# A change to a kernel

A Trainium2 kernel in Tile. Each change is traced through the code before it is run; then its result is given, and at the end why.

## The inputs

From the reference program:

~~~python
D_MODEL = 1024
BATCH = 1
SEQ = 256
DEPTH = 2
NSA_HEADS = 8
NSA_GROUPS = 2
NSA_HPG = NSA_HEADS // NSA_GROUPS
NSA_DK = 64
NSA_DV = 64
CMP_BLOCK = 32
CMP_STRIDE = 16
SLC_BLOCK = 64
N_SELECT = 16
WINDOW = 512
MLA_HEADS = 8
MLA_NOPE = 64
MLA_ROPE = 32
MLA_V = 64
MLA_Q_RANK = 384
MLA_KV_RANK = 256
ROPE_THETA = 10000.0
D_FF = 2816
N_MOD = 9
Q_BLOCK = 128
NORM_EPS = 1e-6
IN_SPLITS = (
    NSA_HEADS * NSA_DK,
    NSA_GROUPS * NSA_DK,
    NSA_GROUPS * NSA_DV,
    NSA_GROUPS * NSA_DK,
    NSA_GROUPS * NSA_DV,
    NSA_GROUPS * NSA_DK,
    NSA_GROUPS * NSA_DV,
    3 * NSA_HEADS,
    MLA_Q_RANK,
    MLA_KV_RANK,
    MLA_ROPE,
    2 * D_MODEL,
)
IN_TOTAL = sum(IN_SPLITS)
kernel_name = "hybrid_nsa_mla_macaron_adaln"
_drawn_inputs = setup_inputs
def setup_inputs(seed: int = 0) -> dict:
    key = jax.random.key(seed)
    keys = iter(jax.random.split(key, 40))
    nrm = lambda shape, s: jax.random.normal(next(keys), shape, jnp.float32) * s
    L, D = DEPTH, D_MODEL
    return {
        "x": nrm((BATCH, SEQ, D), 1.0),
        "c": nrm((BATCH, D), 1.0),
        "w_ada": nrm((L, D, N_MOD * D), D ** -0.5),
        "b_ada": nrm((L, N_MOD * D), 0.02),
        "ffn1_gate": nrm((L, D, D_FF), D ** -0.5),
        "ffn1_up": nrm((L, D, D_FF), D ** -0.5),
        "ffn1_down": nrm((L, D_FF, D), D_FF ** -0.5),
        "ffn2_gate": nrm((L, D, D_FF), D ** -0.5),
        "ffn2_up": nrm((L, D, D_FF), D ** -0.5),
        "ffn2_down": nrm((L, D_FF, D), D_FF ** -0.5),
        "w_in": nrm((L, D, IN_TOTAL), D ** -0.5),
        "cmpk_w1": nrm((L, CMP_BLOCK * NSA_DK, NSA_DK), (CMP_BLOCK * NSA_DK) ** -0.5),
        "cmpk_w2": nrm((L, NSA_DK, NSA_DK), NSA_DK ** -0.5),
        "cmpk_pe": nrm((L, CMP_BLOCK, NSA_DK), 0.5),
        "cmpv_w1": nrm((L, CMP_BLOCK * NSA_DV, NSA_DV), (CMP_BLOCK * NSA_DV) ** -0.5),
        "cmpv_w2": nrm((L, NSA_DV, NSA_DV), NSA_DV ** -0.5),
        "cmpv_pe": nrm((L, CMP_BLOCK, NSA_DV), 0.5),
        "mla_q_norm": 1.0 + nrm((L, MLA_Q_RANK), 0.02),
        "mla_w_uq": nrm((L, MLA_Q_RANK, MLA_HEADS * (MLA_NOPE + MLA_ROPE)), MLA_Q_RANK ** -0.5),
        "mla_kv_norm": 1.0 + nrm((L, MLA_KV_RANK), 0.02),
        "mla_w_uk": nrm((L, MLA_KV_RANK, MLA_HEADS * MLA_NOPE), MLA_KV_RANK ** -0.5),
        "mla_w_uv": nrm((L, MLA_KV_RANK, MLA_HEADS * MLA_V), MLA_KV_RANK ** -0.5),
        "w_branch_a": nrm((L, NSA_HEADS * NSA_DV, D), (NSA_HEADS * NSA_DV) ** -0.5),
        "w_branch_b": nrm((L, MLA_HEADS * MLA_V, D), (MLA_HEADS * MLA_V) ** -0.5),
        "w_out": nrm((L, D, D), D ** -0.5),
        "final_norm": 1.0 + nrm((D,), 0.02),
    }
def setup_inputs(seed=0):
    import zlib
    import numpy as np
    out = dict(_drawn_inputs(seed))
    spreads = {}
    factors = {'cmpk_pe': 4.887, 'mla_q_norm': 8.0, 'mla_kv_norm': 8.0, 'final_norm': 2.798}
    for name, (base, spread) in spreads.items():
        noise = np.random.default_rng([zlib.crc32(name.encode()), seed]).standard_normal(out[name].shape)
        drawn = base * np.exp(spread * noise) if base else spread * noise
        out[name] = __import__('jax').numpy.asarray(drawn.astype(out[name].dtype))
    for name, factor in factors.items():
        out[name] = (out[name] * factor).astype(out[name].dtype)
    return out
~~~

## The kernel

This version passes the check below. Parts that the changes do not touch are left out, as marked.

~~~python
import numpy as np
import concourse.bass as bass
import concourse.tile as tile
from concourse import mybir
from concourse.masks import make_identity
from concourse._compat import with_exitstack
F32 = mybir.dt.float32
F32R = mybir.dt.float32r
AF = mybir.ActivationFunctionType
ALU = mybir.AluOpType
AX = mybir.AxisListType
P = 128
D = 1024
KD = D // P
S = 256
NH = S // P
DEPTH = 2
FF = 2816
KF = FF // P
NMOD = 9
EPS = 1e-6
H = 8
NEG = 1.0e33
SLOPES = [2.0 ** (-8.0 * (h + 1) / H) for h in range(H)]
TAB_D, TAB_M, TAB_C, TAB_T, TAB_COS, TAB_SIN, TAB_BD, TAB_SL, TAB_Q, TAB_COL, TAB_END = (
    0, 256, 512, 768, 1024, 1088, 1152, 1160, 1168, 1172, 1204)
def shape_tables():
    f = np.float32
    tab = np.zeros((P, TAB_END), f)
# ... lines 30 to 38 left out
    for hf in range(NH):
# ... lines 40 to 56 left out
    tab[:, TAB_COS:TAB_COS + 64] = cs.reshape(P, 64)
    tab[:, TAB_SIN:TAB_SIN + 64] = sn.reshape(P, 64)
    hh = np.arange(P)[:, None] // 16
    tab[:, TAB_BD:TAB_BD + H] = np.where(hh == np.arange(H)[None, :], f(0.5), f(0))
    tab[:, TAB_SL:TAB_SL + H] = slopes[None, :]
    tab[:64, TAB_Q:TAB_Q + 4] = f(-0.125) / slopes[None, :4]
    tab[64:, TAB_Q:TAB_Q + 4] = f(-0.125) / slopes[None, 4:]
    tab[:, TAB_COL:TAB_COL + 32] = (np.arange(P)[:, None] % 32 == np.arange(32)[None, :]).astype(f)
    return tab
@with_exitstack
def hybrid_trunk(ctx, tc, t, out):
    nc = tc.nc
    PSUM = bass.MemoryType.PSUM
    const = ctx.enter_context(tc.tile_pool(name="const", bufs=1))
    raws = ctx.enter_context(tc.tile_pool(name="raws", bufs=4))
    wsp = ctx.enter_context(tc.tile_pool(name="wsp", bufs=4))
    EXTRA = 3
    DELAY = (3, 4)
    keep = ctx.enter_context(tc.tile_pool(name="keep", bufs=1))
    scr = ctx.enter_context(tc.tile_pool(name="scr", bufs=3))
    small = ctx.enter_context(tc.tile_pool(name="small", bufs=4))
    psum = ctx.enter_context(tc.tile_pool(name="psum", bufs=3, space=PSUM))
    bank_pools = [psum]
    bank_count = [0]
    def mmps():
        bank_count[0] += 1
        return bank_pools[bank_count[0] % len(bank_pools)].tile([P, 512], F32, name="mm", tag="mm")
    def trps():
        return psum.tile([P, 512], F32, name="tr", tag="tr", bufs=2)
    def mm(o, a, b, start, stop):
        nc.tensor.matmul(o, a, b, start=start, stop=stop)
    def tr(o, a):
        nc.tensor.transpose(o, a, ident)
    ident = const.tile([P, P], F32, name="ident")
    make_identity(nc, ident)
    ones = const.tile([P, P], F32, name="ones")
    nc.gpsimd.memset(ones, 1.0)
    c_in = const.tile([P, KD], F32, name="c_in")
    nc.scalar.dma_start(c_in, t["c"].rearrange("o (p j) -> (o p) j", p=P))
    tab = const.tile([P, TAB_END], F32, name="tab")
    nc.scalar.dma_start(tab[:, TAB_COL:TAB_END], t["tab"][:, TAB_COL:TAB_END])
    binit = const.tile([P, 512], F32, name="binit")
    nc.gpsimd.memset(binit, 0.0)
    cact = const.tile([P, KD], F32, name="cact")
    nc.scalar.activation(cact, c_in, AF.Silu)
    x = keep.tile([P, NH, D], F32, name="x")
    colmask = tab[:, TAB_COL:TAB_COL + 32]
    def raw_tile():
        return raws.tile([P, 2048], F32, name="raw", tag="raw")
# ... lines 106 to 108 left out
    POOL_KINDS = "coqt"
    def pool_unit(pool):
        return (pool.tile([P, 1024], F32R, name="whi", tag="whi"),
                pool.tile([P, 1024], F32R, name="wlo", tag="wlo"))
    unit_alloc["w"] = lambda: pool_unit(wsp)
    def split_unit(src, dims, perm=None, kind=None):
# ... lines 115 to 122 left out
        hv = hi[:, :n].rearrange(pat, **kw)
        lv = lo[:, :n].rearrange(pat, **kw)
        pairs = [(hv, lv, src)] if perm is None else perm(hv, lv, src)
        for a, b, s in pairs:
            nc.scalar.activation(a, s, AF.Copy)
            eng = nc.gpsimd if kind in POOL_KINDS else nc.vector
            eng.tensor_tensor(b, s, a.bitcast(F32), ALU.subtract)
        return hv, lv
    mods = {}
    def column_sums(ps, vec, a, start, stop):
        av = a.rearrange("p (j i r) -> p j i r", j=4, i=4)
        for i in range(4):
            mm(ps[32 * i:32 * i + 32, :P].rearrange("p (j r) -> p j r", j=4), vec, av[:, :, i, :], start, stop)
    def pick_columns(ps):
        m = small.tile([P, 4, 32], F32, name="mcol", tag="mcol", bufs=1)
        nc.vector.tensor_tensor(m, ps[:, :P].rearrange("p (j r) -> p j r", j=4),
                                colmask[:, None, :].to_broadcast([P, 4, 32]), ALU.mult)
        cs = small.tile([P, 4], F32, name="cs", tag="cs", bufs=2)
        nc.vector.tensor_reduce(cs, m, AX.X, ALU.add)
        return cs
    def add_bias(l, ch, n, cs):
        if (l, ch) not in mods:
            mods[l, ch] = small.tile([P, KD], F32, name="col", tag="col", bufs=8)
        nc.vector.scalar_tensor_tensor(mods[l, ch][:, n * 4:n * 4 + 4], cs, 1.0 if ch in (1, 4, 7) else 0.0,
                                       bcols[:, l, ch * 8 + n * 4:ch * 8 + n * 4 + 4], ALU.add, ALU.add)
    def first_columns():
        cb = scr.tile([P, KD, 32], F32, name="cb", tag="rtmp", bufs=2)
        nc.vector.tensor_copy(cb, cact[:, :, None].to_broadcast([P, KD, 32]))
        wv = t["w_ada"][0].rearrange("(p j) n -> p j n", p=P)
        for n in range(2):
            for ch in (1, 0):
                n0 = ch * D + n * 512
                ps = trps()
                for j in range(0, KD, 4):
                    r = raw_tile()
                    rv = r.rearrange("p (j n) -> p j n", j=4)
                    nc.sync.dma_start(rv, wv[:, j:j + 4, n0:n0 + 512])
                    for jj in range(4):
                        column_sums(ps, cb[:, j + jj, :], rv[:, jj, :], j + jj == 0, j + jj == KD - 1)
                add_bias(0, ch, n, pick_columns(ps))
    def ada_half(l, ch, n):
        acc = keep.tile([P, 512], F32, name="acc", tag="acc", bufs=2)
        row = ch in (2, 5, 8)
        n0 = ch * D + n * 512
        wv = t["w_ada"][l].rearrange("(p j) n -> p j n", p=P)
        if row:
            nc.scalar.dma_start(binit[0:1, :], t["b_ada"][l:l + 1, n0:n0 + 512])
        for j in range(0, KD, 4):
            r = raw_tile()
            rv = r.rearrange("p (j n) -> p j n", j=4)
            nc.sync.dma_start(rv, wv[:, j:j + 4, n0:n0 + 512])
            for jj in range(4):
                cj = cact[:, j + jj:j + jj + 1]
                if j + jj == 0 and not row:
                    nc.vector.tensor_scalar_mul(acc, rv[:, jj, :], cj)
                else:
                    nc.vector.scalar_tensor_tensor(acc, rv[:, jj, :], cj, binit if j + jj == 0 else acc,
                                                   ALU.mult, ALU.add)
            yield
        if row:
            if n == 0:
                mods[l, ch] = keep.tile([P, D], F32, name="g", tag="g", bufs=2)
            ps = trps()
            mm(ps, ones, acc, True, True)
            nc.scalar.activation(mods[l, ch][:, n * 512:(n + 1) * 512], ps, AF.Copy, scale=1.0 if ch == 5 else 0.5)
        else:
            ps = trps()
            column_sums(ps, ones[:, :32], acc, True, True)
            cs = pick_columns(ps)
            add_bias(l, ch, n, cs)
    ada_gen = [None]
    def ada_load(chunks):
        def g():
            for l, ch, n in chunks:
                yield from ada_half(l, ch, n)
        ada_gen[0] = g()
    def ada_step(n=1):
        for _ in range(n):
            if ada_gen[0] is not None:
                try:
                    next(ada_gen[0])
                except StopIteration:
                    ada_gen[0] = None
    def ada_flush():
        while ada_gen[0] is not None:
            ada_step()
    def rstd_of(sumsq, n, w):
        v = small.tile([P, w], F32, name="var", tag="var%d" % w)
        nc.vector.tensor_scalar(v, sumsq, 1.0 / n, EPS, ALU.mult, ALU.add)
        sd = small.tile([P, w], F32, name="sd", tag="sd%d" % w)
        nc.scalar.activation(sd, v, AF.Sqrt)
        r = small.tile([P, w], F32, name="rstd", tag="rstd%d" % w)
        nc.vector.reciprocal(r, sd)
        a = small.tile([P, w], F32, name="nw", tag="nw%d" % w)
# ... lines 217 to 222 left out
    def square_chunk(hf, c):
        if c == 0:
            ssq[hf] = small.tile([P, 4], F32, name="ss", tag="ss")
        junk = scr.tile([P, 512], F32, name="junk", tag="junk", bufs=1)
        ss = ssq[hf]
        nc.scalar.activation(junk, x[:, hf, c * 512:(c + 1) * 512], AF.Square, accum_out=ss[:, c:c + 1])
        if c == 0:
            nc.vector.tensor_scalar(ss[:, 2:3], ss[:, 0:1], 1.0 / D, EPS, ALU.mult, ALU.add)
            nc.scalar.activation(ss[:, 3:4], ss[:, 2:3], AF.Sqrt)
    def half_rstd(hf):
        ss = ssq[hf]
        w = small.tile([P, 4], F32, name="rs", tag="rs")
        v, sd, r, a = (w[:, i:i + 1] for i in range(4))
        nc.vector.scalar_tensor_tensor(v, ss[:, 1:2], 1.0 / D, ss[:, 2:3], ALU.mult, ALU.add)
        nc.scalar.activation(sd, v, AF.Sqrt)
        nc.vector.reciprocal(r, sd)
        nc.vector.scalar_tensor_tensor(a, v, r, r, ALU.mult, ALU.mult)
        nc.vector.tensor_scalar(a, a, -0.5, 1.5, ALU.mult, ALU.add)
        return r, a
    def norm_mod(hf, uhi, ulo, sc, sh):
        r, a = half_rstd(hf)
        xn = scr.tile([P, D], F32, name="xn", tag="s4")
        for b in range(2):
            nc.vector.tensor_scalar(xn[:, b * 512:(b + 1) * 512], x[:, hf, b * 512:(b + 1) * 512], r, a,
                                    ALU.mult, ALU.mult)
        def rest():
            uf = scr.tile([P, KD, P], F32, name="uf", tag="s4")
            for b in range(2):
                ps = trps()
                for i in range(4):
                    tr(ps[:, i * P:(i + 1) * P], xn[:, (b * 4 + i) * P:(b * 4 + i + 1) * P])
                for i in range(4):
                    k = b * 4 + i
                    if i % 2 == 1:
                        nc.scalar.activation(uf[:, k, :], ps[:, i * P:(i + 1) * P], AF.Identity,
                                             scale=sc[:, k:k + 1], bias=sh[:, k:k + 1])
                    else:
                        nc.vector.tensor_scalar(uf[:, k, :], ps[:, i * P:(i + 1) * P],
                                                sc[:, k:k + 1], sh[:, k:k + 1], ALU.mult, ALU.add)
                o = slice(hf * P, (hf + 1) * P)
                nc.scalar.activation(uhi[:, b * 4:b * 4 + 4, o], uf[:, b * 4:b * 4 + 4, :], AF.Copy)
                nc.vector.tensor_tensor(ulo[:, b * 4:b * 4 + 4, o], uf[:, b * 4:b * 4 + 4, :],
                                        uhi[:, b * 4:b * 4 + 4, o].bitcast(F32), ALU.subtract)
        return rest
    pending = []
    def tick():
        for p in list(pending):
            p[0] -= 1
            if p[0] <= 0:
                pending.remove(p)
                p[1]()
    def flush(ps):
        for p in list(ps):
            if p in pending:
                pending.remove(p)
                p[1]()
    def new_u():
        uhi = keep.tile([P, KD, S], F32R, name="uhi", tag="uhi")
        ulo = keep.tile([P, KD, S], F32R, name="ulo", tag="ulo")
        return uhi, ulo
    def ktiles(a):
        return [a[:, k] for k in range(a.shape[1])]
    def xs_gemm(units, shi, slo, n, evac, tail, post=None):
        xs_group([(units, n, evac, tail)], shi, slo, post)
    def xs_group(gemms, shi, slo, post=None):
        rest = []
        for units, n, evac, tail in gemms:
            ps = [mmps(), mmps()]
            nk = sum(len(u[1]) for u in units)
            done = [0, 0]
            def part(hf, hv, lv, ks, ps=ps, nk=nk, done=done, n=n):
                o = slice(hf * P, (hf + 1) * P)
                for i, k in enumerate(ks):
                    first = done[hf] == 0
                    done[hf] += 1
                    mm(ps[hf][:, :n], shi[k][:, o], hv[:, i, :], first, False)
                    mm(ps[hf][:, :n], shi[k][:, o], lv[:, i, :], False, False)
                    mm(ps[hf][:, :n], slo[k][:, o], hv[:, i, :], False, done[hf] == nk)
            n0 = len(units) - tail
            for f, ks in units[:n0]:
                hv, lv = f()
                for hf in range(NH):
                    part(hf, hv, lv, ks)
            rest.append((part, [(f(), ks) for f, ks in units[n0:]], evac, ps))
        old = list(pending)
        for hf in range(NH):
            if hf == 1:
                flush(old)
            for part, us, evac, ps in rest:
                for (hv, lv), ks in us:
                    part(hf, hv, lv, ks)
                    tick()
                evac(hf, ps[hf])
            if post is not None:
                flush(pending)
                post(hf)
    def stream_units(wv, nk, n, kper, uper, ada_every=0, kinds=None):
        units = []
        state = {}
        for k0 in range(0, nk, uper):
            def f(k0=k0):
                r0 = k0 // kper * kper
                if r0 not in state:
                    kk = min(kper, nk - r0)
                    r = raw_tile()
                    rv = r[:, :kk * n].rearrange("p (k n) -> p k n", k=kk)
                    nc.sync.dma_start(rv, wv[:, r0:r0 + kk, :])
                    state.clear()
                    state[r0] = rv
                    if ada_every:
                        ada_step(ada_every)
                u = min(uper, nk - k0)
                return split_unit(state[r0][:, k0 - r0:k0 - r0 + u, :], [u, n],
                                  kind=kinds[k0 // uper] if kinds else None)
            units.append((f, list(range(k0, min(k0 + uper, nk)))))
        return units
    def ws_tile(ps, hv, lv, mhi, mlo, nk):
        for k in range(nk):
            mm(ps, hv[:, k, :], mhi[:, k, :], k == 0, False)
            mm(ps, hv[:, k, :], mlo[:, k, :], False, False)
            mm(ps, lv[:, k, :], mhi[:, k, :], False, k == nk - 1)
    def add_residual(hf, c, ps, g):
        sl = slice(c * 512, (c + 1) * 512)
        tmp = scr.tile([P, 512], F32, name="rtmp", tag="rtmp", bufs=2)
        nc.vector.tensor_tensor(tmp, ps, g[:, sl], ALU.mult)
        nc.vector.tensor_tensor(x[:, hf, sl], x[:, hf, sl], tmp, ALU.add)
        square_chunk(hf, c)
    def ffn(l, which, uhi, ulo, ada_plan, post):
        wg = t["ffn%d_gate" % which][l].rearrange("(k p) n -> p k n", p=P)
        wu = t["ffn%d_up" % which][l].rearrange("(k p) n -> p k n", p=P)
        wd = t["ffn%d_down" % which][l].rearrange("(k p) n -> p k n", p=P)
        gch = 2 if which == 1 else 8
        with tc.tile_pool(name="ffn", bufs=1) as fp, tc.tile_pool(name="fu", bufs=EXTRA) as fu, \
                tc.tile_pool(name="fps", bufs=3, space=PSUM) as fps:
            hhi = fp.tile([P, KF, S], F32R, name="hhi")
            hlo = fp.tile([P, KF, S], F32R, name="hlo")
            unit_kinds[:] = ["w"] * 4 + ["f"] * EXTRA
            unit_alloc["f"] = lambda: pool_unit(fu)
            bank_pools[:] = [psum, fps]
            ada_load(ada_plan)
            gp = []
            def evac_up(hf, ps):
                sg = fp.tile([P, 512], F32, name="sgx", tag="sgx", bufs=2)
                nc.scalar.activation(sg, gp[hf], AF.Silu)
                nc.vector.tensor_tensor(sg, ps, sg, ALU.mult)
                pt = trps()
                for i in range(4):
                    tr(pt[:, i * P:(i + 1) * P], sg[:, i * P:(i + 1) * P])
                pv = pt.rearrange("p (k n) -> p k n", k=4)
                o = slice(hf * P, (hf + 1) * P)
                nc.scalar.activation(hhi[:, 0:4, o], pv, AF.Copy)
                nc.vector.tensor_tensor(hlo[:, 0:4, o], pv, hhi[:, 0:4, o].bitcast(F32), ALU.subtract)
            xs_group([(stream_units(wg[:, :, :512], KD, 512, 4, 2), 512, lambda hf, ps: gp.append(ps), 4),
                      (stream_units(wu[:, :, :512], KD, 512, 4, 2), 512, evac_up, 4)], ktiles(uhi), ktiles(ulo))
            for grp in range(2, KF // 2):
                rg, ru = raw_tile(), raw_tile()
                rgv = rg.rearrange("p (k n) -> p k n", k=KD)
                ruv = ru.rearrange("p (k n) -> p k n", k=KD)
                nc.sync.dma_start(rgv, wg[:, :, grp * 256:(grp + 1) * 256])
                nc.sync.dma_start(ruv, wu[:, :, grp * 256:(grp + 1) * 256])
                ada_step(1 + grp % 2)
                for i in range(2):
                    f = grp * 2 + i
                    ps = mmps()
                    hv, lv = split_unit(rgv[:, :, i * P:(i + 1) * P], [KD, P])
                    ws_tile(ps[:, :256], hv, lv, uhi, ulo, KD)
                    hv, lv = split_unit(ruv[:, :, i * P:(i + 1) * P], [KD, P])
                    ws_tile(ps[:, 256:], hv, lv, uhi, ulo, KD)
                    sg = fp.tile([P, S], F32, name="sg", tag="sg", bufs=2)
                    nc.scalar.activation(sg, ps[:, :256], AF.Silu)
                    hf32 = fp.tile([P, S], F32, name="hf32", tag="hf32", bufs=2)
                    nc.vector.tensor_tensor(hf32, ps[:, 256:], sg, ALU.mult)
                    nc.scalar.activation(hhi[:, f, :], hf32, AF.Copy)
                    nc.vector.tensor_tensor(hlo[:, f, :], hf32, hhi[:, f, :].bitcast(F32), ALU.subtract)
            for c in range(2):
                units = stream_units(wd[:, :, c * 512:(c + 1) * 512], KF, 512, 4, 2, 1 - c)
                def evac(hf, ps, c=c):
                    add_residual(hf, c, ps, mods[l, gch])
                if c == 1:
                    ada_flush()
                xs_gemm(units, ktiles(hhi), ktiles(hlo), 512, evac, 6 if c else 0, post if c else None)
            unit_kinds[:] = ["w"]
            bank_pools[:] = [psum]
    def token_mix(l, uhi, ulo, ada_plan, post):
        uhk, ulk = ktiles(uhi), ktiles(ulo)
        w_in = t["w_in"][l].rearrange("(k p) n -> p k n", p=P)
        with tc.tile_pool(name="tm", bufs=1) as tp, tc.tile_pool(name="aps", bufs=2, space=PSUM) as aps:
            def sps():
                return aps.tile([P, 512], F32, name="sc", tag="sc")
            def ops_():
                return aps.tile([P, 512], F32, name="po", tag="po", bufs=1)
            ada_load(ada_plan)
            sig = tp.tile([P, NH, 2 * D], F32, name="sig", tag="sig")
            unit_alloc["c"] = lambda: tuple(tp.tile([P, 1024], F32R, name="ux%d" % i, tag="cT%d" % i) for i in range(2))
            unit_alloc["o"] = lambda: tuple(tp.tile([P, 1024], F32R, name="uo%d" % i, tag="oa%d" % i) for i in range(2))
            unit_alloc["t"] = lambda: tuple(tp.tile([P, 1024], F32R, name="ut%d" % i, tag="t" + "AB"[i])
                                            for i in range(2))
            def qa_unit():
                u = tp.tile([P, 2, 1024], F32R, name="uq", tag="qa")
                return u[:, 0], u[:, 1]
            unit_alloc["q"] = qa_unit
            def merge_spec(c, kinds=None):
                def evac(hf, ps):
                    nc.scalar.activation(sig[:, hf, c * 512:(c + 1) * 512], ps, AF.Tanh, scale=0.5)
                return (stream_units(w_in[:, :, 1976 + c * 512:1976 + (c + 1) * 512], KD, 512, 4, 2, 0, kinds),
                        512, evac, 4)
            xs_group([merge_spec(0, "wwww"), merge_spec(1, "coqt")], uhk, ulk)
            gate = tp.tile([P, NH, 24], F32, name="gate")
            cqs = scr.tile([P, NH, 384], F32, name="cqs", tag="s4")
            cks = scr.tile([P, NH, 288], F32, name="cks", tag="s4")
            lss = tp.tile([P, 4], F32, name="lss")
            def evac_cq(hf, ps):
                nc.scalar.activation(gate[:, hf, :], ps[:, :24], AF.Tanh, scale=0.5)
                nc.vector.tensor_scalar(gate[:, hf, :], gate[:, hf, :], 0.5, 0.5, ALU.mult, ALU.add)
                nc.vector.tensor_copy(cqs[:, hf, :], ps[:, 24:408])
                junk = scr.tile([P, 512], F32, name="junk", tag="junk", bufs=1)
                nc.scalar.activation(junk[:, :384], ps[:, 24:408], AF.Square, scale=(256.0 / 384.0) ** 0.5,
                                     accum_out=lss[:, hf:hf + 1])
            def evac_ck(hf, ps):
                nc.vector.tensor_copy(cks[:, hf, :], ps[:, :288])
                junk = scr.tile([P, 512], F32, name="junk", tag="junk", bufs=1)
                nc.scalar.activation(junk[:, :256], ps[:, :256], AF.Square, accum_out=lss[:, 2 + hf:3 + hf])
            xs_gemm(stream_units(w_in[:, :, 1280:1688], KD, 408, 4, 2, 1), uhk, ulk, 408, evac_cq, 0)
            xs_gemm(stream_units(w_in[:, :, 1688:1976], KD, 288, 4, 2, 1), uhk, ulk, 288, evac_ck, 0)
            lr = rstd_of(lss, 256, 4)
            for hf in range(NH):
                nc.vector.tensor_scalar_mul(cqs[:, hf, :], cqs[:, hf, :], lr[:, hf:hf + 1])
                nc.vector.tensor_scalar_mul(cks[:, hf, :256], cks[:, hf, :256], lr[:, 2 + hf:3 + hf])
            win2 = scr.tile([P, 2, 16, 2, 15], F32, name="win", tag="s4")
            win = [win2[:, i] for i in range(2)]
            r = raw_tile()
            rv = r.rearrange("p (k n) -> p k n", k=KD)
            nc.sync.dma_start(rv, w_in[:, :, 512:768])
            ada_step()
            for i in range(2):
                hv, lv = split_unit(rv[:, :, i * P:(i + 1) * P], [KD, P])
                ps = mmps()
                ws_tile(ps[:, :256], hv, lv, uhi, ulo, KD)
                pv = ps[:, :256].rearrange("p (n s j) -> p j s n", s=8, j=2)
                for g in range(2):
                    for jj in range(2):
                        for a in range(2):
                            c0 = pe_col(l, i) + 8 * a
                            nc.vector.tensor_tensor(
                                win[i][jj * 64:(jj + 1) * 64, 8 * a:8 * a + 8, g, :],
                                pv[g * 64:(g + 1) * 64, jj, :, a:a + 15],
                                cols[jj * 64:(jj + 1) * 64, c0:c0 + 8][:, :, None].to_broadcast([64, 8, 15]),
                                ALU.add)
            qT = tp.tile([P, 4, S], F32, name="qT", tag="tA")
            for pp in range(2):
                r = raw_tile()
                rv = r.rearrange("p (k g n) -> p k g n", k=KD, g=2)
                for g in range(2):
                    nc.sync.dma_start(rv[:, :, g, :], w_in[:, :, g * 256 + pp * 128:g * 256 + pp * 128 + 128])
                ada_step()
                for i in range(2):
                    def perm(hv, lv, src, i=i):
                        return [(hv[:, :, g * 64:(g + 1) * 64], lv[:, :, g * 64:(g + 1) * 64],
                                 rv[:, :, g, i * 64:(i + 1) * 64]) for g in range(2)]
                    hv, lv = split_unit(None, [KD, P], perm)
                    ps = mmps()
                    ws_tile(ps[:, :256], hv, lv, uhi, ulo, KD)
                    ti = TAB_Q + pp * 2 + i
                    nc.scalar.activation(qT[:, pp * 2 + i, :], ps[:, :256], AF.Copy, scale=tab[:, ti:ti + 1])
            cT = [tp.tile([P, 5, S], F32R, name="cT%d" % i, tag="cT%d" % i) for i in range(2)]
            for j in range(5):
                ps = trps()
                src = cqs if j < 3 else cks
                jj = j if j < 3 else j - 3
                for hf in range(NH):
                    tr(ps[:, hf * P:(hf + 1) * P], src[:, hf, jj * P:(jj + 1) * P])
                cc = cols[:, norm_col(l, j):norm_col(l, j) + 1]
                nc.scalar.activation(cT[0][:, j, :], ps[:, :S], AF.Copy, scale=cc)
                nc.vector.scalar_tensor_tensor(cT[1][:, j, :], ps[:, :S], cc, cT[0][:, j, :].bitcast(F32),
                                               ALU.mult, ALU.subtract)
            rc = raw_tile()
            w1 = rc.rearrange("p (i s n) -> p i s n", i=2, s=16)
            for i, nm in enumerate(("cmpk_w1", "cmpv_w1")):
                nc.sync.dma_start(w1[:, i], t[nm][l].rearrange("(s p) n -> p s n", p=P))
            w2 = tp.tile([64, 2, 64], F32, name="w2")
            for i, nm in enumerate(("cmpk_w2", "cmpv_w2")):
                nc.sync.dma_start(w2[:, i, :], t[nm][l])
            ps = trps()
            for i in range(2):
                for s in range(16):
                    mm(ps[:64, i * 30:i * 30 + 30], w1[:, i, s, :], win[i][:, s].rearrange("p g n -> p (g n)"),
                       s == 0, s == 15)
            hx = tp.tile([64, 60], F32, name="hx")
            nc.vector.tensor_copy(hx, ps[:64, :60])
            hq = tp.tile([64, 60], F32, name="hq")
# ... lines 513 to 515 left out
            ht = tp.tile([64, 60], F32, name="ht")
            nc.scalar.activation(ht, hq, AF.Tanh, scale=float(np.sqrt(2.0 / np.pi)))
            hid = tp.tile([64, 2, 2, 15], F32, name="hid")
            nc.vector.scalar_tensor_tensor(hid.rearrange("p a b c -> p (a b c)"), ht, 1.0, hx, ALU.add, ALU.mult)
            kv = tp.tile([P, 2, 512], F32, name="kv", tag="tB")
# ... lines 521 to 539 left out
            def evac_v(hf, ps):
                nc.scalar.activation(vt[:, hf].rearrange("p a b -> p (a b)"), ps[:, :256], AF.Copy)
            xs_gemm(units, uhk, ulk, 256, evac_v, 0)
            kcT = tp.tile([P, 2, 16], F32, name="kcT")
# ... lines 544 to 549 left out
            hrep = tp.tile([64, H, 16], F32, name="hrep")
# ... lines 551 to 556 left out
            vrep = tp.tile([P, 64], F32, name="vrep")
            nc.vector.tensor_copy(vrep, ps[:, :64])
            vbd = tp.tile([P, 4, 2, 64], F32, name="vbd")
# ... lines 560 to 568 left out
            vm = tp.tile([P, NH, 512], F32, name="vm")
            def evac_vm(hf, ps):
                nc.scalar.activation(vm[:, hf, :], ps, AF.Copy)
            xs_gemm([(lambda: split_unit(rvv, [2, 512]), [0, 1])], ktiles(cT[0])[3:], ktiles(cT[1])[3:], 512, evac_vm, 0)
            kr = scr.tile([P, NH, P], F32, name="kr", tag="junk", bufs=1)
            nc.gpsimd.memset(kr, 0.0)
            k2 = tp.tile([P, NH, 32], F32, name="k2")
# ... lines 576 to 585 left out
            krT = scr.tile([P, S], F32, name="krT", tag="rtmp", bufs=2)
# ... lines 587 to 590 left out
            qall = tp.tile([P, H, S], F32, name="qall", tag="qa")
            kall = tp.tile([P, H, S], F32, name="kall", tag="ka")
            def latent_operands(j):
# ... lines 594 to 597 left out
                rv = uq_raw[-1]
                def perm(hv, lv, src):
                    o = []
                    for h in range(2):
                        s = rv[:, :, j % 2 * 2 + h, :]
                        o.append((hv[:, :, h, 0:96], lv[:, :, h, 0:96], s))
                        o.append((hv[:, :, h, 96:112], lv[:, :, h, 96:112], s[:, :, 80:96]))
                        o.append((hv[:, :, h, 112:128], lv[:, :, h, 112:128], s[:, :, 64:80]))
                    return o
# ... lines 607 to 621 left out
            pcT = tp.tile([P, S], F32, name="pcT")
            pst = trps()
            for hf in range(NH):
                sc = tp.tile([P, H, 16], F32, name="sc", tag="sc", bufs=2)
# ... lines 626 to 634 left out
                m = small.tile([P, H], F32, name="mc", tag="mc")
# ... lines 636 to 641 left out
                sm = small.tile([P, H], F32, name="smc", tag="smc")
# ... lines 643 to 649 left out
            oT = {"a": [tp.tile([P, 4, S], F32R, name="oa%d" % i, tag="oa%d" % i) for i in range(2)]}
            def finish(ps, b, i):
                nc.scalar.activation(oT[b][0][:, i, :], ps[:, :S], AF.Copy)
                nc.vector.tensor_tensor(oT[b][1][:, i, :], ps[:, :S], oT[b][0][:, i, :].bitcast(F32), ALU.subtract)
            def softmax(s, pv, dist, slope, gcol):
                parts = s.shape[1]
                m = small.tile([P, parts], F32, name="m", tag="m%d" % parts)
                sm = small.tile([P, parts], F32, name="sm", tag="sm%d" % parts)
# ... lines 658 to 668 left out
            def nsa_pair(i):
                po = ops_()
                for g in range(2):
# ... lines 672 to 674 left out
                    for hf in range(NH):
# ... lines 676 to 679 left out
                        s = tp.tile([P, 512], F32, name="s", tag="s", bufs=3)
# ... lines 681 to 684 left out
                    for a in range(2):
# ... lines 686 to 689 left out
                        pT = tp.tile([P, 384], F32, name="pT", tag="pT", bufs=2)
# ... lines 691 to 698 left out
            def mla_pair(j, qa, ka):
                po = ops_()
                for hh in range(2):
# ... lines 702 to 704 left out
                    for hf in range(NH):
# ... lines 706 to 708 left out
                        s = tp.tile([P, 512], F32, name="s", tag="s", bufs=3)
# ... lines 710 to 715 left out
                    pT = tp.tile([P, 384], F32, name="pT", tag="pT", bufs=2)
# ... lines 717 to 724 left out
            oT["b"] = [tp.tile([P, 4, S], F32R, name="ob%d" % i, tag="t" + "AB"[i]) for i in range(2)]
            for j in range(4):
                mla_pair(j, *ops[j])
            y = [scr.tile([P, D], F32, name="y%d" % hf, tag="s4") for hf in range(NH)]
# ... lines 729 to 739 left out
                def evac_a(hf, ps, c=c):
                    co = slice(c * 512, (c + 1) * 512)
                    nc.vector.scalar_tensor_tensor(y[hf][:, co], sig[:, hf, co], 1.0, ps, ALU.add, ALU.mult)
                xs_gemm(ua, ktiles(oT["a"][0]), ktiles(oT["a"][1]), 512, evac_a, 2)
            for c in range(2):
                co = slice(c * 512, (c + 1) * 512)
                if c == 0:
                    yt = [tp.tile([P, 4, S], F32R, name="yt%d" % i, tag="oa%d" % i) for i in range(2)]
                else:
                    yk = tp.tile([P, 2, 4, S], F32R, name="yk", tag="ka")
# ... lines 750 to 752 left out
                def evac_b(hf, ps, c=c, yt=yt):
                    co = slice(c * 512, (c + 1) * 512)
                    tmp = scr.tile([P, 512], F32, name="rtmp", tag="rtmp", bufs=2)
# ... lines 756 to 769 left out
            def sig_units():
                u = tp.tile([P, 4, 1024], F32R, name="us", tag="sig")
                return [(u[:, 0], u[:, 1]), (u[:, 2], u[:, 3])]
            su = []
            def sig_unit():
                if not su:
                    su.extend(sig_units())
                return su.pop(0)
            unit_alloc["s"] = sig_unit
            def out_spec(c, kinds):
                return (stream_units(wo[:, :, c * 512:(c + 1) * 512], KD, 512, 4, 2, 1, kinds), 512,
                        lambda hf, ps: add_residual(hf, c, ps, mods[l, 5]), 4)
            ada_flush()
            xs_group([out_spec(0, "wwww"), out_spec(1, "cqss")], yhi, ylo, post)
    def pe_col(l, i):
        return l * 32 + i * 16
    def norm_col(l, j):
        return 64 + l * 5 + j
    HALVES = lambda l, *chs: [(l, ch, n) for ch in chs for n in range(2)]
    for hf in range(NH):
        nc.sync.dma_start(x[:, hf, :], t["x"][0, hf * P:(hf + 1) * P, :])
    brows = scr.tile([72, DEPTH, P], F32, name="brows", tag="rtmp", bufs=2)
    nc.scalar.dma_start(brows, t["b_ada"].rearrange("l (a b) -> a l b", b=P))
    bcols = const.tile([P, DEPTH, 72], F32, name="bcols")
    pst = trps()
    for l in range(DEPTH):
        nc.tensor.transpose(pst[:, l * 72:(l + 1) * 72], brows[:, l, :], ident[:72, :72])
    nc.scalar.copy(bcols.rearrange("p l a -> p (l a)"), pst[:, :144])
    first_columns()
    rows = scr.tile([16, 4, DEPTH, P], F32, name="rows", tag="s4")
    for i, nm in enumerate(("cmpk_pe", "cmpv_pe")):
        nc.scalar.dma_start(rows[:, i], t[nm].rearrange("l (s j) d -> s l (j d)", j=2))
    nc.scalar.dma_start(rows[:3, 2], t["mla_q_norm"].rearrange("l (a b) -> a l b", b=P))
    nc.scalar.dma_start(rows[:2, 3], t["mla_kv_norm"].rearrange("l (a b) -> a l b", b=P))
    nc.scalar.dma_start(tab[:, :TAB_COL], t["tab"][:, :TAB_COL])
    cols = const.tile([P, 74], F32, name="cols")
    pst = trps()
    for l in range(DEPTH):
        for i, c0, n in ((0, pe_col(l, 0), 16), (1, pe_col(l, 1), 16), (2, norm_col(l, 0), 3), (3, norm_col(l, 3), 2)):
            nc.tensor.transpose(pst[:, c0:c0 + n], rows[:n, i, l, :], ident[:n, :n])
    nc.scalar.copy(cols, pst[:, :74])
    for hf in range(NH):
        for c in range(2):
            square_chunk(hf, c)
    def start_norm(l, sub):
        u = new_u()
        def post(hf):
            pending.append([DELAY[hf], norm_mod(hf, u[0], u[1], mods[l, 3 * sub + 1], mods[l, 3 * sub])])
        return u, post
    def final_norm(hf):
        if hf == 0:
            fnorm[0] = scr.tile([P, D], F32, name="fnorm", tag="s4")
            nc.scalar.dma_start(fnorm[0], t["final_norm"].rearrange("(o n) -> o n", o=1).to_broadcast([P, D]))
        r, a = half_rstd(hf)
        nc.vector.tensor_tensor(r, r, a, ALU.mult)
        o = scr.tile([P, D], F32, name="fin", tag="s4")
        for c in range(2):
            co = slice(c * 512, (c + 1) * 512)
            nc.vector.scalar_tensor_tensor(o[:, co], x[:, hf, co], r, fnorm[0][:, co], ALU.mult, ALU.mult)
            nc.sync.dma_start(out[0, hf * P:(hf + 1) * P, co], o[:, co])
    fnorm = [None]
    subs = [(l, sub) for l in range(DEPTH) for sub in range(3)]
    nxt, post = start_norm(*subs[0])
    for hf in range(NH):
        post(hf)
        flush(pending)
    for i, (l, sub) in enumerate(subs):
        u = nxt
        if i + 1 < len(subs):
            state = {}
            def post(hf, state=state, ls=subs[i + 1]):
                if hf == 0:
                    state["u"], state["post"] = start_norm(*ls)
                state["post"](hf)
        else:
            post = final_norm
        if sub == 0:
            ffn(l, 1, u[0], u[1], HALVES(l, 2, 3, 4, 5, 6) if l == 0 else HALVES(l, 2, 5, 6, 7), post)
        elif sub == 1:
            token_mix(l, u[0], u[1], HALVES(l, 7) if l == 0 else [], post)
        else:
            ffn(l, 2, u[0], u[1], HALVES(l, 8) + (HALVES(l + 1, 0, 1, 3, 4) if l + 1 < DEPTH else []), post)
        if i + 1 < len(subs):
            nxt = state["u"]
_INS = ["x", "c", "w_ada", "b_ada", "ffn1_gate", "ffn1_up", "ffn1_down", "ffn2_gate", "ffn2_up", "ffn2_down",
        "w_in", "cmpk_w1", "cmpk_w2", "cmpk_pe", "cmpv_w1", "cmpv_w2", "cmpv_pe", "mla_q_norm", "mla_w_uq",
        "mla_kv_norm", "mla_w_uk", "mla_w_uv", "w_branch_a", "w_branch_b", "w_out", "final_norm"]
def kernel(**inputs):
    import concourse.bacc as bacc
# ... lines 859 to 861 left out
    for name in _INS + ["tab"]:
        a = shape_tables() if name == "tab" else np.ascontiguousarray(np.asarray(inputs[name]))
        arrays["in_" + name] = a
        t[name] = nc.dram_tensor("in_" + name, a.shape, mybir.dt.from_np(a.dtype), kind="ExternalInput").ap()
    out = nc.dram_tensor("out_0_dram", (1, S, D), F32, kind="ExternalOutput").ap()
# ... lines 867 to 871 left out
~~~

## The check

Each version is built for the chip and then run in the instruction-level simulator with its race detector on. The run must end, and the outputs must be finite and agree with the reference within bounds. A version can fail by a data race, a semaphore race, a deadlock, NaN or inf, wrong values, a read of memory that it has not written, or a refusal by the build. The simulator fills memory that was never written with NaN and refuses most reads of bytes that still belong to an earlier tile. Tile gives a tile its slot at its first write; tiles of one tag take their slots in the order in which the code first writes them, while other ready work may be reordered; a deadlock over slots is found when the kernel is built.

## Change 1, to the kernel above

~~~diff
--- before.py
+++ after.py
@@ -73,7 +73,7 @@
     EXTRA = 3
     DELAY = (3, 4)
     keep = ctx.enter_context(tc.tile_pool(name="keep", bufs=1))
-    scr = ctx.enter_context(tc.tile_pool(name="scr", bufs=3))
+    scr = ctx.enter_context(tc.tile_pool(name="scr", bufs=2))
     small = ctx.enter_context(tc.tile_pool(name="small", bufs=4))
     psum = ctx.enter_context(tc.tile_pool(name="psum", bufs=3, space=PSUM))
     bank_pools = [psum]
@@ -145,21 +145,22 @@
             mods[l, ch] = small.tile([P, KD], F32, name="col", tag="col", bufs=8)
         nc.vector.scalar_tensor_tensor(mods[l, ch][:, n * 4:n * 4 + 4], cs, 1.0 if ch in (1, 4, 7) else 0.0,
                                        bcols[:, l, ch * 8 + n * 4:ch * 8 + n * 4 + 4], ALU.add, ALU.add)
-    def first_columns():
-        cb = scr.tile([P, KD, 32], F32, name="cb", tag="rtmp", bufs=2)
-        nc.vector.tensor_copy(cb, cact[:, :, None].to_broadcast([P, KD, 32]))
+    def first_columns(n):
+        if n == 0:
+            cb[0] = const.tile([P, KD, 32], F32, name="cb")
+            nc.vector.tensor_copy(cb[0], cact[:, :, None].to_broadcast([P, KD, 32]))
         wv = t["w_ada"][0].rearrange("(p j) n -> p j n", p=P)
-        for n in range(2):
-            for ch in (1, 0):
-                n0 = ch * D + n * 512
-                ps = trps()
-                for j in range(0, KD, 4):
-                    r = raw_tile()
-                    rv = r.rearrange("p (j n) -> p j n", j=4)
-                    nc.sync.dma_start(rv, wv[:, j:j + 4, n0:n0 + 512])
-                    for jj in range(4):
-                        column_sums(ps, cb[:, j + jj, :], rv[:, jj, :], j + jj == 0, j + jj == KD - 1)
-                add_bias(0, ch, n, pick_columns(ps))
+        for ch in (1, 0):
+            n0 = ch * D + n * 512
+            ps = trps()
+            for j in range(0, KD, 4):
+                r = raw_tile()
+                rv = r.rearrange("p (j n) -> p j n", j=4)
+                nc.sync.dma_start(rv, wv[:, j:j + 4, n0:n0 + 512])
+                for jj in range(4):
+                    column_sums(ps, cb[0][:, j + jj, :], rv[:, jj, :], j + jj == 0, j + jj == KD - 1)
+            add_bias(0, ch, n, pick_columns(ps))
+    cb = [None]
     def ada_half(l, ch, n):
         acc = keep.tile([P, 512], F32, name="acc", tag="acc", bufs=2)
         row = ch in (2, 5, 8)
@@ -245,26 +246,27 @@
         for b in range(2):
             nc.vector.tensor_scalar(xn[:, b * 512:(b + 1) * 512], x[:, hf, b * 512:(b + 1) * 512], r, a,
                                     ALU.mult, ALU.mult)
-        def rest():
-            uf = scr.tile([P, KD, P], F32, name="uf", tag="s4")
-            for b in range(2):
+        def rest(bs=(0, 1)):
+            for b in bs:
+                uf = scr.tile([P, 4, P], F32, name="uf", tag="uf", bufs=2)
                 ps = trps()
                 for i in range(4):
                     tr(ps[:, i * P:(i + 1) * P], xn[:, (b * 4 + i) * P:(b * 4 + i + 1) * P])
                 for i in range(4):
                     k = b * 4 + i
                     if i % 2 == 1:
-                        nc.scalar.activation(uf[:, k, :], ps[:, i * P:(i + 1) * P], AF.Identity,
+                        nc.scalar.activation(uf[:, i, :], ps[:, i * P:(i + 1) * P], AF.Identity,
                                              scale=sc[:, k:k + 1], bias=sh[:, k:k + 1])
                     else:
-                        nc.vector.tensor_scalar(uf[:, k, :], ps[:, i * P:(i + 1) * P],
+                        nc.vector.tensor_scalar(uf[:, i, :], ps[:, i * P:(i + 1) * P],
                                                 sc[:, k:k + 1], sh[:, k:k + 1], ALU.mult, ALU.add)
                 o = slice(hf * P, (hf + 1) * P)
-                nc.scalar.activation(uhi[:, b * 4:b * 4 + 4, o], uf[:, b * 4:b * 4 + 4, :], AF.Copy)
-                nc.vector.tensor_tensor(ulo[:, b * 4:b * 4 + 4, o], uf[:, b * 4:b * 4 + 4, :],
+                nc.scalar.activation(uhi[:, b * 4:b * 4 + 4, o], uf, AF.Copy)
+                nc.vector.tensor_tensor(ulo[:, b * 4:b * 4 + 4, o], uf,
                                         uhi[:, b * 4:b * 4 + 4, o].bitcast(F32), ALU.subtract)
         return rest
     pending = []
+    cols = [None]
     def tick():
         for p in list(pending):
             p[0] -= 1
@@ -284,8 +286,8 @@
         return [a[:, k] for k in range(a.shape[1])]
     def xs_gemm(units, shi, slo, n, evac, tail, post=None):
         xs_group([(units, n, evac, tail)], shi, slo, post)
-    def xs_group(gemms, shi, slo, post=None):
-        rest = []
+    def xs_group(gemms, shi, slo, post=None, mid=None):
+        rest, first = [], []
         for units, n, evac, tail in gemms:
             ps = [mmps(), mmps()]
             nk = sum(len(u[1]) for u in units)
@@ -303,7 +305,16 @@
                 hv, lv = f()
                 for hf in range(NH):
                     part(hf, hv, lv, ks)
-            rest.append((part, [(f(), ks) for f, ks in units[n0:]], evac, ps))
+            h0 = n0 + (tail // 2 if mid else 0)
+            first.append((part, [(f(), ks) for f, ks in units[n0:h0]]))
+            rest.append((part, [(f if mid else f(), ks) for f, ks in units[h0:]], evac, ps))
+        if mid:
+            for hf in range(NH):
+                for part, us in first:
+                    for (hv, lv), ks in us:
+                        part(hf, hv, lv, ks)
+            mid()
+            rest = [(part, [(f(), ks) for f, ks in us], evac, ps) for part, us, evac, ps in rest]
         old = list(pending)
         for hf in range(NH):
             if hf == 1:
@@ -347,7 +358,7 @@
         nc.vector.tensor_tensor(tmp, ps, g[:, sl], ALU.mult)
         nc.vector.tensor_tensor(x[:, hf, sl], x[:, hf, sl], tmp, ALU.add)
         square_chunk(hf, c)
-    def ffn(l, which, uhi, ulo, ada_plan, post):
+    def ffn(l, which, uhi, ulo, ada_plan, post, mid=None):
         wg = t["ffn%d_gate" % which][l].rearrange("(k p) n -> p k n", p=P)
         wu = t["ffn%d_up" % which][l].rearrange("(k p) n -> p k n", p=P)
         wd = t["ffn%d_down" % which][l].rearrange("(k p) n -> p k n", p=P)
@@ -373,7 +384,7 @@
                 nc.scalar.activation(hhi[:, 0:4, o], pv, AF.Copy)
                 nc.vector.tensor_tensor(hlo[:, 0:4, o], pv, hhi[:, 0:4, o].bitcast(F32), ALU.subtract)
             xs_group([(stream_units(wg[:, :, :512], KD, 512, 4, 2), 512, lambda hf, ps: gp.append(ps), 4),
-                      (stream_units(wu[:, :, :512], KD, 512, 4, 2), 512, evac_up, 4)], ktiles(uhi), ktiles(ulo))
+                      (stream_units(wu[:, :, :512], KD, 512, 4, 2), 512, evac_up, 4)], ktiles(uhi), ktiles(ulo), mid=mid)
             for grp in range(2, KF // 2):
                 rg, ru = raw_tile(), raw_tile()
                 rgv = rg.rearrange("p (k n) -> p k n", k=KD)
@@ -448,8 +459,7 @@
             for hf in range(NH):
                 nc.vector.tensor_scalar_mul(cqs[:, hf, :], cqs[:, hf, :], lr[:, hf:hf + 1])
                 nc.vector.tensor_scalar_mul(cks[:, hf, :256], cks[:, hf, :256], lr[:, 2 + hf:3 + hf])
-            win2 = scr.tile([P, 2, 16, 2, 15], F32, name="win", tag="s4")
-            win = [win2[:, i] for i in range(2)]
+            win = [scr.tile([P, 16, 2, 15], F32, name="win%d" % i, tag="uf", bufs=2) for i in range(2)]
             r = raw_tile()
             rv = r.rearrange("p (k n) -> p k n", k=KD)
             nc.sync.dma_start(rv, w_in[:, :, 512:768])
@@ -466,7 +476,7 @@
                             nc.vector.tensor_tensor(
                                 win[i][jj * 64:(jj + 1) * 64, 8 * a:8 * a + 8, g, :],
                                 pv[g * 64:(g + 1) * 64, jj, :, a:a + 15],
-                                cols[jj * 64:(jj + 1) * 64, c0:c0 + 8][:, :, None].to_broadcast([64, 8, 15]),
+                                cols[0][jj * 64:(jj + 1) * 64, c0:c0 + 8][:, :, None].to_broadcast([64, 8, 15]),
                                 ALU.add)
             qT = tp.tile([P, 4, S], F32, name="qT", tag="tA")
             for pp in range(2):
@@ -491,7 +501,7 @@
                 jj = j if j < 3 else j - 3
                 for hf in range(NH):
                     tr(ps[:, hf * P:(hf + 1) * P], src[:, hf, jj * P:(jj + 1) * P])
-                cc = cols[:, norm_col(l, j):norm_col(l, j) + 1]
+                cc = cols[0][:, norm_col(l, j):norm_col(l, j) + 1]
                 nc.scalar.activation(cT[0][:, j, :], ps[:, :S], AF.Copy, scale=cc)
                 nc.vector.scalar_tensor_tensor(cT[1][:, j, :], ps[:, :S], cc, cT[0][:, j, :].bitcast(F32),
                                                ALU.mult, ALU.subtract)
@@ -795,19 +805,6 @@
     for l in range(DEPTH):
         nc.tensor.transpose(pst[:, l * 72:(l + 1) * 72], brows[:, l, :], ident[:72, :72])
     nc.scalar.copy(bcols.rearrange("p l a -> p (l a)"), pst[:, :144])
-    first_columns()
-    rows = scr.tile([16, 4, DEPTH, P], F32, name="rows", tag="s4")
-    for i, nm in enumerate(("cmpk_pe", "cmpv_pe")):
-        nc.scalar.dma_start(rows[:, i], t[nm].rearrange("l (s j) d -> s l (j d)", j=2))
-    nc.scalar.dma_start(rows[:3, 2], t["mla_q_norm"].rearrange("l (a b) -> a l b", b=P))
-    nc.scalar.dma_start(rows[:2, 3], t["mla_kv_norm"].rearrange("l (a b) -> a l b", b=P))
-    nc.scalar.dma_start(tab[:, :TAB_COL], t["tab"][:, :TAB_COL])
-    cols = const.tile([P, 74], F32, name="cols")
-    pst = trps()
-    for l in range(DEPTH):
-        for i, c0, n in ((0, pe_col(l, 0), 16), (1, pe_col(l, 1), 16), (2, norm_col(l, 0), 3), (3, norm_col(l, 3), 2)):
-            nc.tensor.transpose(pst[:, c0:c0 + n], rows[:n, i, l, :], ident[:n, :n])
-    nc.scalar.copy(cols, pst[:, :74])
     for hf in range(NH):
         for c in range(2):
             square_chunk(hf, c)
@@ -818,21 +815,43 @@
         return u, post
     def final_norm(hf):
         if hf == 0:
-            fnorm[0] = scr.tile([P, D], F32, name="fnorm", tag="s4")
-            nc.scalar.dma_start(fnorm[0], t["final_norm"].rearrange("(o n) -> o n", o=1).to_broadcast([P, D]))
+            for c in range(2):
+                fnorm[c] = scr.tile([P, 512], F32, name="fnorm%d" % c, tag="uf", bufs=2)
+                nc.scalar.dma_start(fnorm[c], t["final_norm"].rearrange("(o n) -> o n", o=1)
+                                    [:, c * 512:(c + 1) * 512].to_broadcast([P, 512]))
         r, a = half_rstd(hf)
         nc.vector.tensor_tensor(r, r, a, ALU.mult)
         o = scr.tile([P, D], F32, name="fin", tag="s4")
         for c in range(2):
             co = slice(c * 512, (c + 1) * 512)
-            nc.vector.scalar_tensor_tensor(o[:, co], x[:, hf, co], r, fnorm[0][:, co], ALU.mult, ALU.mult)
+            nc.vector.scalar_tensor_tensor(o[:, co], x[:, hf, co], r, fnorm[c], ALU.mult, ALU.mult)
             nc.sync.dma_start(out[0, hf * P:(hf + 1) * P, co], o[:, co])
-    fnorm = [None]
+    fnorm = [None, None]
     subs = [(l, sub) for l in range(DEPTH) for sub in range(3)]
+    first_columns(0)
     nxt, post = start_norm(*subs[0])
     for hf in range(NH):
         post(hf)
-        flush(pending)
+    rests = [p[1] for p in pending]
+    pending.clear()
+    for r in rests:
+        r((0,))
+    def mid():
+        first_columns(1)
+        for r in rests:
+            r((1,))
+        rows = scr.tile([16, 4, DEPTH, P], F32, name="rows", tag="s4")
+        for i, nm in enumerate(("cmpk_pe", "cmpv_pe")):
+            nc.scalar.dma_start(rows[:, i], t[nm].rearrange("l (s j) d -> s l (j d)", j=2))
+        nc.scalar.dma_start(rows[:3, 2], t["mla_q_norm"].rearrange("l (a b) -> a l b", b=P))
+        nc.scalar.dma_start(rows[:2, 3], t["mla_kv_norm"].rearrange("l (a b) -> a l b", b=P))
+        nc.scalar.dma_start(tab[:, :TAB_COL], t["tab"][:, :TAB_COL])
+        cols[0] = const.tile([P, 74], F32, name="cols")
+        pst = trps()
+        for l in range(DEPTH):
+            for i, c0, n in ((0, pe_col(l, 0), 16), (1, pe_col(l, 1), 16), (2, norm_col(l, 0), 3), (3, norm_col(l, 3), 2)):
+                nc.tensor.transpose(pst[:, c0:c0 + n], rows[:n, i, l, :], ident[:n, :n])
+        nc.scalar.copy(cols[0], pst[:, :74])
     for i, (l, sub) in enumerate(subs):
         u = nxt
         if i + 1 < len(subs):
@@ -844,7 +863,8 @@
         else:
             post = final_norm
         if sub == 0:
-            ffn(l, 1, u[0], u[1], HALVES(l, 2, 3, 4, 5, 6) if l == 0 else HALVES(l, 2, 5, 6, 7), post)
+            ffn(l, 1, u[0], u[1], HALVES(l, 2, 3, 4, 5, 6) if l == 0 else HALVES(l, 2, 5, 6, 7), post,
+                mid if l == 0 else None)
         elif sub == 1:
             token_mix(l, u[0], u[1], HALVES(l, 7) if l == 0 else [], post)
         else:
~~~

### Trace

1. Hunks in order.
 - `scr` default `bufs` goes from 3 to 2, which affects tag `s4`.
 - `first_columns(n)` handles one 512-column half. `cb` moves from `scr` tag `rtmp` to `const`, held in `cb[0]`.
 - `rest(bs)`: `uf` becomes `[P, 4, P]`, tag `uf`, two slots, one per `b`.
 - `cols = [None]` becomes a holder.
 - `xs_group` gains `mid` and `first`; `ffn` gains `mid` and passes it to the gate/up group.
 - `win2` becomes two `win%d` tiles in tag `uf`; the readers of `cols` use `cols[0]`.
 - The set-up block (`rows`, `tab`, `cols`) moves into `mid()`.
 - `fnorm` becomes two `[P, 512]` tiles in tag `uf`.
 - Start-up keeps `rests`, runs `r((0,))`, and leaves `r((1,))` to `mid`.

2. Names. `cb = [None]` stands after the `def` but runs before the first call, `first_columns(0)`. `cols[0]` is assigned in `mid`, which the first `ffn` calls (`mid if l == 0 else None`); its printed readers are in `token_mix`, which is traced later. `rests` is bound before the loop that reaches `mid`. `fnorm = [None, None]` precedes any call of `final_norm`. Every printed name resolves.

3. Half-built modulation columns: can `rest((0,))` read unwritten bytes? `first_columns(0)` runs ch 1 and then ch 0, creates `mods[0,1]` and `mods[0,0]`, and writes columns 0:4. `start_norm` passes those tiles. For b = 0, `k = b * 4 + i` is 0..3, so it reads `sc[:, 0:1]` to `sc[:, 3:4]`, all written. In `mid`, `first_columns(1)` finds the keys present, writes columns 4:8 of the same tiles, and then b = 1 reads 4..7. `bcols` is copied before either call. Nothing is read early.

4. The first gate/up group with `mid`. Each gemm has nk = 8, `uper` 2, hence 4 units and tail 4: n0 = 0, h0 = 0 + 2 = 2. `first` holds units 0 and 1 (k 0..3) of gate and up, four units in all. Their matmuls read `shi[k]`, `slo[k]` for k 0..3, that is `uhi[:, 0:4]` and `ulo[:, 0:4]` for both halves. Both `r((0,))` calls wrote `uhi[:, 0:4, o]` and `ulo[:, 0:4, o]` for hf 0 and 1. The remaining k 4..7 are read after `mid` has run `r((1,))`. The reads stay within written bytes.

5. Accumulation flags. `done[hf]` starts at 0, so k = 0 gives start True on the first matmul of each bank. After `first`, done = [4, 4]; the rest take it to 8, and only then `done[hf] == nk` gives stop. The four accumulators are separate `mm` tiles, each one bank. The transposes and column sums inside `mid` go to `tr` tiles. The Trainium skill states that a first matmul clears the written bits of its own 2 KiB bank only, so the open groups keep their sums across `mid`.

6. Does `state` in `stream_units` survive the split? Gate f0 loads rows 0..3 and f1 finds r0 = 0 in `state`; up does the same with its own `state`. After `mid`, f2 has r0 = 4, loads anew and clears the old entry; f3 reuses it. `ada_every` is 0 here, so no generator step is displaced.

7. Unit and raw slots. Unit kinds are four `w` plus three `f`; the selection lies in the left-out part of `split_unit`. The first four units are read by both halves before `mid`, so if the eighth unit reuses a slot, that slot's readers do not depend on the eighth unit. Raw tiles with four slots are first written in code order: four for `first_columns(0)`, one gate, one up, four in `mid`, one gate, one up. Each is consumed by column sums or a split that precedes the tile four places later. No cycle.

8. PSUM. With `ffn` open: `mm` 3 + `tr` 2 + `fps` 3 = 8 banks, unchanged. The group takes four `mm` tiles from two pools of three, and `mid` takes none. In `mid` the `tr` tiles go one after another: two column sums, four... corrected: two, since each `r((1,))` runs only b = 1; then `pst`. Each is evacuated by Vector or Scalar work that needs no later `tr` tile.

9. Tag `s4` with two slots. Start: xn0 and xn1 fill both. `rows` is third; it waits for xn0, whose last read is `r((1,))` for hf 0, written before `rows` in `mid`. `rows` is 4·2·128·4 = 4096 B, equal to `xn`. Does `rows` hang on anything behind it? It is read by transposes into `pst`, within `mid`. Closed.

10. `s4` in the middle of the run. At the end of an `ffn`, post(0) makes xn0 and post(1) makes xn1, after xn0's rest has run by tick. xn1's rest runs by tick or at `flush(old)` in the next group, before `cqs` and `cks` are written. Those two fill both slots; `win` no longer asks for a third. Their printed uses come before `y`; some cks lines (576 to 585) are left out, but they too lie before `y`. y0 and y1 then fill both. Part of `evac_b` and lines 756 to 769, where `y` is turned into `yhi`, are left out; they precede the `out_spec` group whose `post` makes the next `xn`. At the end only the two `fin` tiles use the tag. Two slots cover every printed lifetime.

11. Tag `uf`, two slots of 2048 B. `win%d` is 16·2·15·4 = 1920 B and fits. Could a pending `rest` want `uf` while both `win` tiles live? hf 1's rest ran in the first group of `token_mix`, before `win`; the next posts come in the last group, after the `cmp` matmuls that read `win`. `fnorm0` and `fnorm1` live across both halves; `flush(pending)` before `post(hf)` leaves no rest, and no `uf` follows. `win` is fully written: s 0..15, g 0..1, 15 columns, both 64-partition halves.

12. Late `tab[:, :TAB_COL]`. The early part `TAB_COL:TAB_END` serves `colmask`; printed readers below `TAB_COL`, such as `ti = TAB_Q + ...`, are in `token_mix`, after `mid`. Operands: `uf` as a whole `[P,4,P]` against `uhi[:, b*4:b*4+4, o]` has equal shapes, with Scalar and Vector on SBUF. The `fnorm` DMA broadcasts a sliced source, and a repeated source is allowed.

13. Space. `scr`: 3·4096 = 12288 before; 2·4096 + 2·2048 = 12288 after. `const` grows by 8·32·4 = 1024 B. In `ffn`: const about 9888, raws 32768, wsp 32768, keep 36864, scr 18432, small about 2370, then hhi/hlo 45056, sgx 4096, sg and hf32 4096, fu 24576: about 210910 of about 208 KiB. In `token_mix` the printed tiles give about 212800; `vt`'s declaration and some lines are left out, so that total cannot be formed. The margin is thin, but no printed sum exceeds it.

14. Weighing. The riskiest new access is the gate/up matmul before `mid` on half-written `uhi`; it closes with `for r in rests: r((0,))` covering k 0..3 for both halves. Slot lifetimes close in code order. What remains is the 1024 B in `const` against an unseen total. The forecast is a pass.

Verdict before the run: it passes the check (chance of passing: 77 in 100).

### Result

The version passed the check.

## Why change 1 passed

A near version deadlocked:

~~~text
DeadlockException: Deadlock detected!
Tile rows_247 (needed by I-248, InstDMACopy from kernel.py::843) is waiting for a slot of tag 's4' of pool 'scr' (bufs=2); all of that tag's slots are held by xn_211, xn_220.
Tile raw_455 (needed by I-456, InstDMACopy from kernel.py::339) is waiting for a slot of tag 'raw' (without tag= or offset=, a tile's tag is its name) of pool 'raws' (bufs=4); all of that tag's slots are held by raw_348, raw_366, raw_390, raw_408.
If the tiles on a line above must be live at the same time, raise bufs= for their tag or give some of them another tag.
  line 885, in kernel: with tile.TileContext(nc) as tc:
~~~

From that version to this one (the hunks that bear on the fault; 4 others are left out):

~~~diff
--- before.py
+++ after.py
@@ -459,6 +460,5 @@
                 nc.vector.tensor_scalar_mul(cqs[:, hf, :], cqs[:, hf, :], lr[:, hf:hf + 1])
                 nc.vector.tensor_scalar_mul(cks[:, hf, :256], cks[:, hf, :256], lr[:, 2 + hf:3 + hf])
-            win2 = scr.tile([P, 2, 16, 2, 15], F32, name="win", tag="s4")
-            win = [win2[:, i] for i in range(2)]
+            win = [scr.tile([P, 16, 2, 15], F32, name="win%d" % i, tag="uf", bufs=2) for i in range(2)]
             r = raw_tile()
             rv = r.rearrange("p (k n) -> p k n", k=KD)
@@ -816,6 +816,8 @@
     def final_norm(hf):
         if hf == 0:
-            fnorm[0] = scr.tile([P, D], F32, name="fnorm", tag="s4")
-            nc.scalar.dma_start(fnorm[0], t["final_norm"].rearrange("(o n) -> o n", o=1).to_broadcast([P, D]))
+            for c in range(2):
+                fnorm[c] = scr.tile([P, 512], F32, name="fnorm%d" % c, tag="uf", bufs=2)
+                nc.scalar.dma_start(fnorm[c], t["final_norm"].rearrange("(o n) -> o n", o=1)
+                                    [:, c * 512:(c + 1) * 512].to_broadcast([P, 512]))
         r, a = half_rstd(hf)
         nc.vector.tensor_tensor(r, r, a, ALU.mult)
@@ -839,16 +841,16 @@
         for r in rests:
             r((1,))
-    rows = scr.tile([16, 4, DEPTH, P], F32, name="rows", tag="s4")
-    for i, nm in enumerate(("cmpk_pe", "cmpv_pe")):
-        nc.scalar.dma_start(rows[:, i], t[nm].rearrange("l (s j) d -> s l (j d)", j=2))
-    nc.scalar.dma_start(rows[:3, 2], t["mla_q_norm"].rearrange("l (a b) -> a l b", b=P))
-    nc.scalar.dma_start(rows[:2, 3], t["mla_kv_norm"].rearrange("l (a b) -> a l b", b=P))
-    nc.scalar.dma_start(tab[:, :TAB_COL], t["tab"][:, :TAB_COL])
-    cols = const.tile([P, 74], F32, name="cols")
-    pst = trps()
-    for l in range(DEPTH):
-        for i, c0, n in ((0, pe_col(l, 0), 16), (1, pe_col(l, 1), 16), (2, norm_col(l, 0), 3), (3, norm_col(l, 3), 2)):
-            nc.tensor.transpose(pst[:, c0:c0 + n], rows[:n, i, l, :], ident[:n, :n])
-    nc.scalar.copy(cols, pst[:, :74])
+        rows = scr.tile([16, 4, DEPTH, P], F32, name="rows", tag="s4")
+        for i, nm in enumerate(("cmpk_pe", "cmpv_pe")):
+            nc.scalar.dma_start(rows[:, i], t[nm].rearrange("l (s j) d -> s l (j d)", j=2))
+        nc.scalar.dma_start(rows[:3, 2], t["mla_q_norm"].rearrange("l (a b) -> a l b", b=P))
+        nc.scalar.dma_start(rows[:2, 3], t["mla_kv_norm"].rearrange("l (a b) -> a l b", b=P))
+        nc.scalar.dma_start(tab[:, :TAB_COL], t["tab"][:, :TAB_COL])
+        cols[0] = const.tile([P, 74], F32, name="cols")
+        pst = trps()
+        for l in range(DEPTH):
+            for i, c0, n in ((0, pe_col(l, 0), 16), (1, pe_col(l, 1), 16), (2, norm_col(l, 0), 3), (3, norm_col(l, 3), 2)):
+                nc.tensor.transpose(pst[:, c0:c0 + n], rows[:n, i, l, :], ident[:n, :n])
+        nc.scalar.copy(cols[0], pst[:, :74])
     for i, (l, sub) in enumerate(subs):
         u = nxt
~~~

`rows` is the third tile of tag `s4`, which now has two slots, both held by the two `xn` tiles until the `r((1,))` transposes inside `mid` read them. What keeps this right is that `rows` and its `pst = trps()` stand in `mid()` after `for r in rests: r((1,))`.

The near version had the same two slots, but wrote `rows` before the loop that calls `ffn` and so `mid`. Its message says that `rows_247` waits for `s4`, held by `xn_211` and `xn_220`.

The rule is stated under the check: tiles of one tag are first written in code order. There `pst`, of tag `tr`, came before every `tr` tile of `mid`. `pst` waits for `rows`, `rows` for `xn`, and `xn` for transposes into later `tr` tiles: a cycle.

The second line of the message fits. The four held `raw` tiles are likely those of `first_columns(1)`, whose column sums also need a later `tr` tile, so the next `stream_units` load finds no slot.

The near version also kept `win` and `fnorm` in `s4`. `win` would be a third tile beside `cqs` and `cks`; whether that alone deadlocks was not run.

On a chip. No chip run of this version is shown, and a pass in the simulator leaves that open.

The trace in hindsight. Step 9 decided it: `rows` is third in `s4`, and xn0's last read is "written before `rows` in `mid`". With step 8, which lists the `tr` tiles in order with `pst` last, that rules out the cycle the near version fell into, although step 14 names the half-written `uhi` as the riskiest access instead.

The recount agrees: 12288 B of `s4` plus `uf` before and after, 1024 B more in `const`, and five `tr` tiles in `mid`.

Steps 7, 10 and 13 rested partly on left-out lines (`split_unit`, the `cks` and `evac_b` lines, `vt`). The pass settles that the space fits and that these slots do not deadlock at build.

To carry over. When a tag loses a slot and a tile's last reader moves into a later callback, check each further tile of that tag that would find all slots held, and each tile of other tags that depends on it: if that reader has to wait for one of them, also through the order within a tag, first write them after that reader in code order, or, as the message says, raise `bufs=` for the tag or give some of its tiles another tag.
